# A change to a kernel

A Trainium2 kernel in Tile for eight cores. Each change is traced through the code before it is run; then its result is given, and at the end why.

## The reference

~~~python
import math
import jax, jax.numpy as jnp
from jax import lax
import numpy as np
D_MODEL = 1024
BATCH = 1
SEQ = 1024
DEPTH = 1
PLE_DIM = 256
WIDTH_A = 1024
CONV_A = 3
WIDTH_B = 1024
CONV_B = 31
N_GROUPS = 4
EXPERTS_PER_GROUP = 8
N_EXPERTS = N_GROUPS * EXPERTS_PER_GROUP
TOP_K_IN_GROUP = 2
D_EXPERT = 512
ROW_BLOCK = 128
EPS = 1e-6
IN_COLS = 3 * WIDTH_A + 2 * WIDTH_B + 2 * D_MODEL
kernel_name = "hybrid_conv_conformer_hiermoe_ple"
def rmsnorm(x, g):
    xf = x.astype(jnp.float32)
    y = xf * lax.rsqrt(jnp.mean(xf * xf, axis=-1, keepdims=True) + EPS)
    return (y * g.astype(jnp.float32)).astype(x.dtype)
def layernorm(x, g, b):
    xf = x.astype(jnp.float32)
    mu = jnp.mean(xf, axis=-1, keepdims=True)
    var = jnp.mean(jnp.square(xf - mu), axis=-1, keepdims=True)
    y = (xf - mu) * lax.rsqrt(var + EPS)
    return (y * g.astype(jnp.float32) + b.astype(jnp.float32)).astype(x.dtype)
def causal_dwconv(u, w):
    k, c = w.shape
    return lax.conv_general_dilated(
        u, w.astype(u.dtype)[:, None, :], window_strides=(1,), padding=[(k - 1, 0)],
        dimension_numbers=("NWC", "WIO", "NWC"), feature_group_count=c)
def token_mixer(h, w_in, conv_a_w, w_out_a, conv_b_w, conv_b_b, ln_b_g, ln_b_b, w_out_b, b_gate, w_o):
    proj = h @ w_in
    cuts = [WIDTH_A, 2 * WIDTH_A, 3 * WIDTH_A, 3 * WIDTH_A + WIDTH_B, 3 * WIDTH_A + 2 * WIDTH_B]
    a_b, a_c, a_x, c_val, c_gate, gates = jnp.split(proj, cuts, axis=-1)
    y_a = (a_b * causal_dwconv(a_c * a_x, conv_a_w)) @ w_out_a
    u = c_val * jax.nn.sigmoid(c_gate)
    u = causal_dwconv(u, conv_b_w) + conv_b_b
    u = jax.nn.silu(layernorm(u, ln_b_g, ln_b_b))
    y_b = u @ w_out_b
    g = jax.nn.sigmoid(gates + b_gate)
    g_a, g_b = jnp.split(g, 2, axis=-1)
    return (g_a * y_a + g_b * y_b) @ w_o
def hierarchical_moe(h, w_rg, b_rg, w_re, b_re, w_gate, w_up, w_down):
    bsz, seq, d = h.shape
    t = bsz * seq
    hf = h.reshape(t, d)
    g_logits = (hf @ w_rg + b_rg).astype(jnp.float32)
    g_prob = jax.nn.softmax(g_logits, axis=-1)
    grp = jnp.argmax(g_logits, axis=-1).astype(jnp.int32)
    p_grp = jnp.take_along_axis(g_prob, grp[:, None], axis=-1)
    e_logits = (hf @ w_re + b_re).astype(jnp.float32).reshape(t, N_GROUPS, EXPERTS_PER_GROUP)
    e_logits = jnp.take_along_axis(e_logits, grp[:, None, None], axis=1)[:, 0]
    top_v, top_i = lax.top_k(e_logits, TOP_K_IN_GROUP)
    gate_w = jax.nn.softmax(top_v, axis=-1) * p_grp
    expert_id = grp[:, None] * EXPERTS_PER_GROUP + top_i.astype(jnp.int32)
    n_assign = t * TOP_K_IN_GROUP
    flat_e = expert_id.reshape(n_assign)
    flat_w = gate_w.reshape(n_assign)
    order = jnp.argsort(flat_e)
    sorted_e = flat_e[order]
    tok = order // TOP_K_IN_GROUP
    counts = jnp.bincount(flat_e, length=N_EXPERTS)
    padded = (counts + ROW_BLOCK - 1) // ROW_BLOCK * ROW_BLOCK
    start = jnp.cumsum(counts) - counts
    pad_end = jnp.cumsum(padded)
    pad_start = pad_end - padded
    dest = pad_start[sorted_e] + (jnp.arange(n_assign, dtype=jnp.int32) - start[sorted_e])
    n_blocks = -(-(n_assign + N_EXPERTS * (ROW_BLOCK - 1)) // ROW_BLOCK)
    buf = jnp.zeros((n_blocks * ROW_BLOCK, d), hf.dtype).at[dest].set(hf[tok])
    block_start = jnp.arange(n_blocks, dtype=jnp.int32) * ROW_BLOCK
    block_expert = jnp.minimum(jnp.searchsorted(pad_end, block_start, side="right"), N_EXPERTS - 1)
    def expert_block(args):
        xb, e = args
        a = xb @ w_gate[e]
        b = xb @ w_up[e]
        return (jax.nn.silu(a) * b) @ w_down[e]
    y_buf = lax.map(expert_block, (buf.reshape(n_blocks, ROW_BLOCK, d), block_expert)).reshape(-1, d)
    y = y_buf[dest] * flat_w[order][:, None].astype(hf.dtype)
    out = jax.ops.segment_sum(y, tok, num_segments=t)
    return out.reshape(bsz, seq, d)
def setup_float32(seed: int = 0) -> dict:
    key = jax.random.key(0)
    ks = jax.random.split(key, 32)
    n = lambda k, shape, s: jax.random.normal(k, shape, jnp.float32) * s
    L, D = DEPTH, D_MODEL
    return {
        "x": n(ks[0], (BATCH, SEQ, D), 1.0),
        "p": n(ks[1], (DEPTH, BATCH, SEQ, PLE_DIM), 1.0),
        "mix_norm_g": 1.0 + n(ks[2], (L, D), 0.02),
        "w_in": n(ks[3], (L, D, IN_COLS), D ** -0.5),
        "conv_a_w": n(ks[4], (L, CONV_A, WIDTH_A), CONV_A ** -0.5),
        "w_out_a": n(ks[5], (L, WIDTH_A, D), WIDTH_A ** -0.5),
        "conv_b_w": n(ks[6], (L, CONV_B, WIDTH_B), CONV_B ** -0.5),
        "conv_b_b": n(ks[7], (L, WIDTH_B), 0.02),
        "ln_b_g": 1.0 + n(ks[8], (L, WIDTH_B), 0.02),
        "ln_b_b": n(ks[9], (L, WIDTH_B), 0.02),
        "w_out_b": n(ks[10], (L, WIDTH_B, D), WIDTH_B ** -0.5),
        "b_gate": n(ks[11], (L, 2 * D), 0.02),
        "w_o": n(ks[12], (L, D, D), D ** -0.5),
        "ffn_norm_g": 1.0 + n(ks[13], (L, D), 0.02),
        "w_router_group": n(ks[14], (L, D, N_GROUPS), D ** -0.5),
        "b_router_group": n(ks[15], (L, N_GROUPS), 0.01),
        "w_router_expert": n(ks[16], (L, D, N_EXPERTS), D ** -0.5),
        "b_router_expert": n(ks[17], (L, N_EXPERTS), 0.01),
        "w_exp_gate": n(ks[18], (L, N_EXPERTS, D, D_EXPERT), D ** -0.5),
        "w_exp_up": n(ks[19], (L, N_EXPERTS, D, D_EXPERT), D ** -0.5),
        "w_exp_down": n(ks[20], (L, N_EXPERTS, D_EXPERT, D), D_EXPERT ** -0.5),
        "ple_norm_g": 1.0 + n(ks[21], (L, D), 0.02),
        "w_ple_gate": n(ks[22], (L, D, D), D ** -0.5),
        "w_ple_proj": n(ks[23], (L, PLE_DIM, D), PLE_DIM ** -0.5),
        "final_norm_g": 1.0 + n(ks[24], (D,), 0.02),
    }
def reference_float32(x, p, mix_norm_g, w_in, conv_a_w, w_out_a, conv_b_w, conv_b_b, ln_b_g, ln_b_b,
              w_out_b, b_gate, w_o, ffn_norm_g, w_router_group, b_router_group, w_router_expert,
              b_router_expert, w_exp_gate, w_exp_up, w_exp_down, ple_norm_g, w_ple_gate, w_ple_proj,
              final_norm_g):
    for i in range(DEPTH):
        h = rmsnorm(x, mix_norm_g[i])
        x = x + token_mixer(h, w_in[i], conv_a_w[i], w_out_a[i], conv_b_w[i], conv_b_b[i],
                            ln_b_g[i], ln_b_b[i], w_out_b[i], b_gate[i], w_o[i])
        h = rmsnorm(x, ffn_norm_g[i])
        x = x + hierarchical_moe(h, w_router_group[i], b_router_group[i], w_router_expert[i],
                                 b_router_expert[i], w_exp_gate[i], w_exp_up[i], w_exp_down[i])
        hp = rmsnorm(x, ple_norm_g[i])
        x = x + jax.nn.sigmoid(hp @ w_ple_gate[i]) * (p[i] @ w_ple_proj[i])
    return rmsnorm(x, final_norm_g)
_drawn_inputs = setup_float32
def setup_float32(seed=0):
    import zlib
    import numpy as np
    out = dict(_drawn_inputs(seed))
    spreads = {}
    factors = {'conv_b_b': 3.19,
     'ln_b_g': 4.443,
     'ln_b_b': 10.896,
     'b_gate': 4.237,
     'b_router_group': 64.0,
     'b_router_expert': 20.176,
     'ple_norm_g': 64.0,
     'final_norm_g': 8.122,
     'ffn_norm_g': 3.361}
    for name, (base, spread) in spreads.items():
        noise = np.random.default_rng([zlib.crc32(name.encode()), seed]).standard_normal(out[name].shape)
        drawn = base * np.exp(spread * noise) if base else spread * noise
        out[name] = __import__('jax').numpy.asarray(drawn.astype(out[name].dtype))
    for name, factor in factors.items():
        out[name] = (out[name] * factor).astype(out[name].dtype)
    return out
def setup_inputs():
    return {k: jnp.asarray(v).astype(jnp.bfloat16) for k, v in setup_float32(0).items()}
def reference(**inputs):
    out = reference_float32(**{k: v.astype(jnp.float32) for k, v in inputs.items()})
    return jax.tree.map(lambda v: v.astype(jnp.bfloat16), out)
~~~

## The kernel

This version passes the check below. Parts that the changes do not touch are left out, as marked.

~~~python
import concourse.bass as bass
import concourse.tile as tile
from concourse import mybir
F32 = mybir.dt.float32
I32 = mybir.dt.int32
F16 = mybir.dt.float16
BF = mybir.dt.bfloat16
ALU = mybir.AluOpType
ACTF = mybir.ActivationFunctionType
AX = mybir.AxisListType
GROUPS = [list(range(8))]
MESH8 = ("core_a", "core_b", "hbm")
# ... lines 13 to 19 left out
def kernel(tc, ins, outs):
    nc = tc.nc
    out = outs[0]
    V, S, G, PE = nc.vector, nc.scalar, nc.gpsimd, nc.tensor
    pid = nc.partition_id()
    from contextlib import ExitStack
    es = ExitStack()
    with es:
        const = es.enter_context(tc.sbuf_pool(name="const", bufs=1))
        big = es.enter_context(tc.sbuf_pool(name="big", bufs=1))
        act = es.enter_context(tc.sbuf_pool(name="act", bufs=1))
        work = es.enter_context(tc.sbuf_pool(name="work", bufs=2))
        es2 = ExitStack()
        early = es2.enter_context(tc.sbuf_pool(name="early", bufs=1))
        ps = es.enter_context(tc.psum_pool(name="ps", bufs=3))
        psa = es.enter_context(tc.psum_pool(name="psa", bufs=1))
        dram = es.enter_context(tc.tile_pool(name="dram", bufs=1, space=bass.MemoryType.DRAM))
        x_d = ins["x"]
        idf = const.tile([128, 128], F32, name="idf")
        G.memset(idf[:], 0.0)
        G.affine_select(out=idf[:], in_=idf[:], compare_op=ALU.not_equal, fill=1.0, base=0,
                        pattern=[[-1, 128]], channel_multiplier=1)
        idb = const.tile([128, 128], BF, name="idb")
        V.tensor_copy(out=idb[:], in_=idf[:])
        onesf = const.tile([128, 128], F32, name="onesf")
        V.memset(onesf[:], 1.0)
        onesh = const.tile([128, 128], F16, name="onesh")
        V.memset(onesh[:], 1.0)
        onesb = const.tile([128, 128], BF, name="onesb")
        V.memset(onesb[:], 1.0)
        upb = const.tile([128, 128], BF, name="upb")
        G.affine_select(out=upb[:], in_=onesb[:], compare_op=ALU.is_ge, fill=0.0, base=0,
                        pattern=[[1, 128]], channel_multiplier=-1)
        iot = const.tile([128, 512], F16, name="iot")
        G.iota(iot[:], pattern=[[1, 512]], base=0, channel_multiplier=0, allow_small_or_imprecise_dtypes=True)
        V.memset(iot[:, 511:512], -5000.0)
        tok1 = const.tile([128, 8], F32, name="tok1")
        G.iota(tok1[:], pattern=[[128, 8]], base=1, channel_multiplier=1, allow_small_or_imprecise_dtypes=True)
        Hd = dram.tile([1024, 1024], BF, name="Hd")
        Yd = dram.tile([1024, 1024], BF, name="Yd")
        epst = const.tile([128, 1], F32, name="epst")
# ... lines 61 to 67 stand in the diff
        win = big.tile([128, 7, 8, 128], BF, name="win", tag="S3")
        w_in = ins["w_in"]
        def load_x(b):
            nc.sync.dma_start(out=xt[b], in_=x_d[0, b * 128:(b + 1) * 128, :])
        def load_w(part):
            nc.sync.dma_start(
                out=win[:, part, :, :],
                in_=w_in[0, :, bass.ds(pid * 128 + part * 1024, 128)].rearrange("(k p) c -> p k c", p=128))
        for b in range(4):
            load_x(b)
        load_w(4)
# ... lines 79 to 89 stand in the diff
        nc.gpsimd.dma_start(out=prm[6:14, :], in_=ins["ln_b_g"][0, :].rearrange("(k p) -> k p", p=128))
        nc.gpsimd.dma_start(out=prm[14:22, :], in_=ins["ln_b_b"][0, :].rearrange("(k p) -> k p", p=128))
        nc.sync.dma_start(out=prm[4:5, :], in_=ins["b_gate"][:, bass.ds(pid * 128, 128)])
        nc.sync.dma_start(out=prm[5:6, :], in_=ins["b_gate"][:, bass.ds(pid * 128 + 1024, 128)])
        for part in (1, 2, 0, 5, 6):
            load_w(part)
        wr = const.tile([128, 8, 36], BF, name="wr")
        nc.gpsimd.dma_start(out=wr[:, :, 0:4], in_=ins["w_router_group"][0, :, :].rearrange("(k p) c -> p k c", p=128))
        nc.gpsimd.dma_start(out=wr[:, :, 4:36], in_=ins["w_router_expert"][0, :, :].rearrange("(k p) c -> p k c", p=128))
        brb = const.tile([128, 36], BF, name="brb")
        nc.gpsimd.dma_start(out=brb[:, 0:4], in_=ins["b_router_group"][0:1, :].broadcast_to((128, 4)))
        nc.gpsimd.dma_start(out=brb[:, 4:36], in_=ins["b_router_expert"][0:1, :].broadcast_to((128, 32)))
        DEP = mybir.DependencyInfo(mybir.DependencyClass.Sync, mybir.DependencyReason.DATA)
        bulk = []
        def bload(out, in_):
            i = nc.sync.dma_start(out=out, in_=in_)
# ... lines 106 to 120 stand in the diff
        hhi = big.tile([128, 8, 1024], F16, name="hhi", tag="S0")
        hlo = big.tile([128, 8, 1024], F16, name="hlo", tag="S1")
        Rb = early.tile([128, 1024], F32, name="Rb")
        def load_t(hf, k):
            hs = slice(hf * 512, (hf + 1) * 512)
            tp = ps.tile([128, 512], BF, name="tp", tag="tp")
            for b in range(4):
                PE.transpose(tp[:, b * 128:(b + 1) * 128], xall[:, hf * 4 + b, k * 128:(k + 1) * 128], idb[:])
            S.activation(out=hhi[:, k, hs], in_=tp[:], func=ACTF.Copy, scale=gmix[:, k:k + 1])
            V.scalar_tensor_tensor(out=hlo[:, k, hs], in0=tp[:], scalar=gmix[:, k:k + 1],
                                   in1=hhi[:, k, hs], op0=ALU.mult, op1=ALU.subtract)
        def load_r(hf):
# ... lines 133 to 139 stand in the diff
                                           op0=ALU.mult, op1=ALU.mult, accum_out=ss[:, b:b + 1])
            return rstd_of(ss[:], "x", 4)
        def bcast_r(hf, r):
            pb = ps.tile([128, 512], F32, name="pb", tag="tp")
            for b in range(4):
                dg = work.tile([128, 128], F32, name="dg", bufs=2)
                V.tensor_scalar(out=dg[:], in0=idf[:], scalar1=r[:, b:b + 1], scalar2=None, op0=ALU.mult)
# ... lines 147 to 158 left out
        def proj(part, h, tag="mm", after=None):
            p_ = ps.tile([128, 512], F32, name=f"pj{part}", tag=tag, bufs=3)
            for k in range(8):
                PE.matmul(p_[:], win[:, part, k, :], hhi[:, k, h * 512:(h + 1) * 512], start=(k == 0), stop=False)
                PE.matmul(p_[:], win[:, part, k, :], hlo[:, k, h * 512:(h + 1) * 512], start=False, stop=(k == 7))
                if after:
                    after(k)
            return p_
        def scaled(p_, h, name):
# ... lines 168 to 180 stand in the diff
        def stack_u(h):
            lo, hi = (0, 539) if h == 0 else (539, UW)
            for c in range(4):
                for j in range(4):
# ... lines 185 to 201 left out
        def a2a(dst, src, pat, stream):
            with tc.collective(replica_groups=GROUPS, shared_outs=[dst], sems=1, stream=stream) as cc:
                (rs,) = cc.sems
                cc.remote_dma_broadcast_einops(dst, src, remote_sem=rs, rearrange=pat)
                cc.wait_inc(rs, 16, acquire=[dst])
        def allgather(dst, src, pat, stream):
            with tc.collective(replica_groups=GROUPS, shared_outs=[dst], sems=1, stream=stream) as cc:
                (rs,) = cc.sems
                cc.remote_dma_broadcast_einops(dst, src, remote_sem=rs, repeat=pat)
                cc.wait_inc(rs, 16, acquire=[dst])
# ... lines 212 to 221 left out
        def proj_g(h, js=(0, 1)):
            for j in js:
                tg = scaled(proj(5 + j, h), h, "tg")
                S.activation(out=sendG[:, 4 * h:4 * h + 4, j, :], in_=tg[:].rearrange("p (b t) -> p b t", t=128),
                             func=ACTF.Tanh, scale=0.5, bias=hbias[:, j:j + 1])
        recvA = early.tile([128, 8, 128], F32, name="recvA")
        recvG = early.tile([128, 8, 2, 128], F32, name="recvG")
        recvB = early.tile([128, 8, 128], F32, name="recvB")
        for k in range(8):
# ... lines 231 to 243 stand in the diff
        par = const.tile([128, 32], F32, name="par")
        V.tensor_copy(out=par[:], in_=pp[:])
# ... lines 246 to 259 stand in the diff
                               in0=wst[:].rearrange("p c m -> p (c m)").unsqueeze(2).broadcast_to((128, 32, 32)), scalar=0.5,
                               in1=dmask[:].unsqueeze(1).broadcast_to((128, 32, 32)), op0=ALU.mult, op1=ALU.mult)
        wbig = {}
        for n, tg_ in (("w_out_b", "S4"), ("w_out_a", "S5"), ("w_o", "S6")):
            wbig[n] = big.tile([128, 8, 1024], BF, name=n, tag=tg_)
            for q in range(4):
                bload(wbig[n][:, 2 * q:2 * q + 2, :], ins[n][0, q * 256:(q + 1) * 256, :].rearrange("(k p) c -> p k c", p=128))
# ... lines 267 to 273 left out
        S.activation(out=ucth[:], in_=recvB[:], func=ACTF.Copy)
# ... lines 275 to 280 left out
        V.tensor_scalar(out=mu[:], in0=pm[:], scalar1=1.0 / 1024, scalar2=None, op0=ALU.mult)
        dd = early.tile([128, 8, 128], F32, name="dd", tag="u2")
        V.tensor_tensor(out=dd[:], in0=recvB[:], in1=mu[:].unsqueeze(1).broadcast_to((128, 8, 128)), op=ALU.subtract)
        sqb = early.tile([128, 8, 128], F32, name="sqb", tag="sB")
        S.activation(out=sqb[:], in_=dd[:], func=ACTF.Square)
        proj_g(0, (0,))
        pv = psa.tile([128, 128], F32, name="pv", tag="ln")
        for r in range(8):
            PE.matmul(pv[:], onesf[:], sqb[:, r, :], start=(r == 0), stop=(r == 7))
# ... lines 290 to 309 stand in the diff
        nc.sync.dma_start(out=xown[:], in_=x_d[0, bass.ds(pid * 128, 128), :])
        pown = act.tile([128, 256], BF, name="pown")
        nc.sync.dma_start(out=pown[:], in_=ins["p"][0, 0, :, :])
        zt = work.tile([128, 1024], BF, name="zt", tag="w2k", bufs=5)
# ... lines 314 to 319 stand in the diff
            S.activation(out=hi[:], in_=src, func=ACTF.Copy)
            V.tensor_tensor(out=lo[:], in0=src, in1=hi[:], op=ALU.subtract)
            return hi, lo
        def ymat(w, hi, lo, hb):
            py = ps.tile([128, 4, 128], F32, name="py", tag="mm", bufs=3)
            for db in range(4):
# ... lines 326 to 331 left out
        S.activation(out=var[:], in_=pv[:], func=ACTF.Sqrt, scale=1.0 / 1024, bias=epst[:])
        rsb = work.tile([128, 128], F32, name="rsb", bufs=1)
        V.reciprocal(out=rsb[:], in_=var[:])
        V.tensor_tensor(out=dd[:], in0=dd[:], in1=rsb[:].unsqueeze(1).broadcast_to((128, 8, 128)), op=ALU.mult)
# ... lines 336 to 340 left out
        for hb in range(2):
            py = ymat("w_out_b", uh, ul, hb)
# ... lines 343 to 345 left out
        ml = early.tile([128, 8, 128], F16, name="mgl", tag="spl", bufs=2)
        mg = early.tile([128, 8, 128], F32, name="mg", tag="sA")
        for hb in range(2):
            hb4 = slice(hb * 4, hb * 4 + 4)
            V.scalar_tensor_tensor(out=yb[:, hb4, :], in0=recvG[:, hb4, 1, :], scalar=1.0, in1=yb[:, hb4, :], op0=ALU.add, op1=ALU.mult)
            py = ymat("w_out_a", sah, sal, hb)
            V.scalar_tensor_tensor(out=mg[:, hb4, :], in0=recvG[:, hb4, 0, :], scalar=1.0, in1=py[:], op0=ALU.add, op1=ALU.mult)
# ... lines 353 to 365 stand in the diff
            for r in range(4 * hb, 4 * hb + 4):
                for h in range(2):
                    PE.matmul(po[h][:], mh[:, r, :], wbig["w_o"][:, r, h * 512:(h + 1) * 512], start=(r == 0), stop=False)
                    PE.matmul(po[h][:], ml[:, r, :], wbig["w_o"][:, r, h * 512:(h + 1) * 512], start=False, stop=(r == 7))
        for h in range(2):
            V.scalar_tensor_tensor(out=x2[:, h * 512:(h + 1) * 512], in0=po[h][:], scalar=0.5, in1=xown[:, h * 512:(h + 1) * 512],
                                   op0=ALU.mult, op1=ALU.add)
        ms.__exit__(None, None, None)
# ... lines 374 to 400 stand in the diff
        V.tensor_scalar(out=ngm[:], in0=gm[:], scalar1=-1.0, scalar2=None, op0=ALU.mult)
        eg = work.tile([128, 4], F32, name="eg")
        gs = work.tile([128, 1], F32, name="gs")
        S.activation(out=eg[:], in_=lg[:, 0:4], func=ACTF.Exp, bias=ngm[:], accum_out=gs[:])
        pen = work.tile([128, 4], F32, name="pen")
        V.tensor_scalar(out=pen[:], in0=lg[:, 0:4], scalar1=gm[:], scalar2=-1e30, op0=ALU.is_lt, op1=ALU.mult)
        el = work.tile([128, 4, 8], F32, name="el")
        V.tensor_tensor(out=el[:], in0=lg[:, 4:36].rearrange("p (g e) -> p g e", e=8),
                        in1=pen[:].unsqueeze(2).broadcast_to((128, 4, 8)), op=ALU.add)
        elf = el[:].rearrange("p g e -> p (g e)")
        t8 = work.tile([128, 8], F32, name="t8")
        V.max(out=t8[:], in_=elf)
        nv1 = work.tile([128, 1], F32, name="nv1")
        V.tensor_scalar(out=nv1[:], in0=t8[:, 0:1], scalar1=-1.0, scalar2=None, op0=ALU.mult)
        ex = work.tile([128, 32], F32, name="ex")
        S.activation(out=ex[:], in_=elf, func=ACTF.Exp, bias=nv1[:])
        wm = work.tile([128, 32], F32, name="wm")
        den = work.tile([128, 1], F32, name="den")
        V.scalar_tensor_tensor(out=wm[:], in0=elf, scalar=t8[:, 1:2], in1=ex[:], op0=ALU.is_ge, op1=ALU.mult, accum_out=den[:])
        V.tensor_tensor(out=den[:], in0=den[:], in1=gs[:], op=ALU.mult)
        V.reciprocal(out=den[:], in_=den[:])
# ... lines 422 to 429 stand in the diff
        ptot = ps.tile([128, 32], F32, name="ptot", tag="tp")
        PE.matmul(ptot[:], onesb[:], Mf, start=True, stop=True)
        ppre = ps.tile([128, 32], F32, name="ppre", tag="tp")
        PE.matmul(ppre[:], upb[:], Mf, start=True, stop=True)
        tot = work.tile([128, 32], F32, name="tot")
        V.tensor_copy(out=tot[:], in_=ptot[:])
        incl = work.tile([128, 32], F32, name="incl")
# ... lines 437 to 442 stand in the diff
        for c in range(NCH):
            for w_, src in ((0, excl[0:1, 0:32:8]), (1, incl[0:1, 7:32:8])):
                V.tensor_scalar(out=ivf[:, w_, c, :], in0=src, scalar1=-511.0 * c, scalar2=0.0, op0=ALU.add, op1=ALU.max)
        V.tensor_scalar(out=ivf[:], in0=ivf[:], scalar1=511.0, scalar2=None, op0=ALU.min)
        V.tensor_tensor(out=ivf[:, 1], in0=ivf[:, 1], in1=ivf[:, 0], op=ALU.subtract)
# ... lines 448 to 479 stand in the diff
                slc = work.tile([128, 8], F32, name="slc")
                V.tensor_scalar(out=slc[:], in0=slot[:], scalar1=-511.0 * c, scalar2=None, op0=ALU.add)
            oh = late.tile([128, 8, 512], F16, name="oh", tag="oh")
            for b in range(8):
                V.tensor_scalar(out=oh[:, b, :], in0=iot[:], scalar1=slc[:, b:b + 1], scalar2=None, op0=ALU.is_equal)
            pi = ps.tile([128, 4, 4], F32, name="pi", tag="tp")
# ... lines 486 to 495 left out
            _, vn = nc.values_load_multi_w_load_instructions(iv[0:1, 12 + 4 * c:16 + 4 * c], engines=[ET.PE, ET.Activation, ET.DVE], min_val=1, max_val=511)
            _, vb = nc.values_load_multi_w_load_instructions(iv[0:1, 4 * c:4 * c + 4], engines=[ET.DVE, ET.Pool], min_val=0, max_val=511)
            for i in range(4):
# ... lines 499 to 506 left out
                else:
                    S.activation(out=hTs[:, :, i * 128:(i + 1) * 128], in_=tpx[:], func=ACTF.Copy)
            pes = [PE.shape_register(g) for g in range(4)]
            dvs = [V.shape_register(g) for g in range(4)]
            acs_ = [S.shape_register(g) for g in range(4)]
            for g in range(4):
                PE.move_shape([pes[g]], [[(1, vn[g])]])
                S.move_shape([acs_[g]], [[(1, vn[g])]])
# ... lines 515 to 550 stand in the diff
                    PE.transpose(tpo[:, k, :], yTs[:, k, i * 128:(i + 1) * 128], idb[:])
                yr = late.tile([128, 1024], BF, name="yr", tag="rw", bufs=4)
                if i % 2 == 0:
                    V.tensor_scalar(out=yr[:], in0=tpo[:].rearrange("p k t -> p (k t)"), scalar1=wsl[:, i:i + 1], scalar2=None, op0=ALU.mult)
                else:
                    S.activation(out=yr[:], in_=tpo[:].rearrange("p k t -> p (k t)"), func=ACTF.Copy, scale=wsl[:, i:i + 1])
                sc_ = G.indirect_dma_start(out=Yd[:, :], out_offset=bass.IndirectOffsetOnAxis(ap=idxs[:, i:i + 1], axis=0),
                                     in_=yr[:], in_offset=None, bounds_check=1023, oob_is_err=False)
                for o_ in scs:
# ... lines 560 to 572 stand in the diff
            for h in range(2):
                cc.remote_dma_broadcast_einops(Z[:, :, h * 512:(h + 1) * 512], Yd[:, h * 512:(h + 1) * 512],
# ... lines 575 to 582 stand in the diff
        pT = act.tile([128, 2, 128], BF, name="pT")
        V.tensor_copy(out=pT[:], in_=tpp[:])
        for h in range(2):
            for k in range(2):
                PE.matmul(pq[h][:], pT[:, k, :], wpp[:, k, h * 512:(h + 1) * 512], start=(k == 0), stop=(k == 1))
        ss3 = work.tile([128, 2], F32, name="ss3")
        hp = late.tile([128, 1024], BF, name="hp", tag="rw", bufs=4)
        hpT = late.tile([128, 8, 128], BF, name="hpT", tag="rw", bufs=4)
        junk = late.tile([128, 1024], BF, name="junk", tag="hE", bufs=2)
        for h in range(2):
            hs = slice(h * 512, (h + 1) * 512)
# ... lines 594 to 607 left out
        V.tensor_tensor(out=ss3s[:], in0=ss3[:, 0:1], in1=ss3[:, 1:2], op=ALU.add)
        r3 = rstd_of(ss3s[:], "p")
        r3h = work.tile([128, 1], F32, name="r3h")
        V.tensor_scalar(out=r3h[:], in0=r3[:], scalar1=0.5, scalar2=None, op0=ALU.mult)
        ss4 = work.tile([128, 2], F32, name="ss4")
        for h in range(2):
# ... lines 614 to 620 stand in the diff
            V.scalar_tensor_tensor(out=x2[:, hs], in0=tg[:], scalar=0.5, in1=x2[:, hs], op0=ALU.mult, op1=ALU.add)
            S.activation(out=junk[:, hs], in_=x2[:, hs], func=ACTF.Square, accum_out=ss4[:, h:h + 1])
        ss4s = work.tile([128, 1], F32, name="ss4s")
        V.tensor_tensor(out=ss4s[:], in0=ss4[:, 0:1], in1=ss4[:, 1:2], op=ALU.add)
        r4 = rstd_of(ss4s[:], "o")
        ofin = late.tile([128, 1024], BF, name="ofin", tag="rw", bufs=4)
        oall = big.tile([128, 8, 1024], BF, name="oall", tag="S0")
        with tc.collective(replica_groups=GROUPS, shared_outs=[oall[:]], sems=2, stream="O") as cc:
            for h in range(2):
                hs = slice(h * 512, (h + 1) * 512)
                V.scalar_tensor_tensor(out=ofin[:, hs], in0=x2[:, hs], scalar=r4[:], in1=gfin[:, hs], op0=ALU.mult, op1=ALU.mult)
                cc.remote_dma_broadcast_einops(oall[:, :, hs], ofin[:, hs], remote_sem=cc.sems[h], repeat="R p f -> S p R f")
            for h in range(2):
                cc.wait_inc(cc.sems[h], 16, acquire=[oall[:, :, h * 512:(h + 1) * 512]])
        for h in range(2):
            hs = slice(h * 512, (h + 1) * 512)
            nc.sync.dma_start(out=out[0, :, hs].rearrange("(r p) f -> p r f", p=128), in_=oall[:, :, hs])
~~~

## The check

Each version is built for the chip and then run in the instruction-level simulator with its race detector on. The run must end, and the outputs must be finite and agree with the reference within bounds. A version can fail by a data race, a semaphore race, a deadlock, NaN or inf, wrong values, a read of memory that it has not written, or a refusal by the build. The simulator fills memory that was never written with NaN and refuses most reads of bytes that still belong to an earlier tile. Tile gives a tile its slot at its first write; tiles of one tag take their slots in the order in which the code first writes them, while other ready work may be reordered; a deadlock over slots is found when the kernel is built.

## Change 1, to the kernel above

~~~diff
--- before.py
+++ after.py
@@ -61,7 +61,9 @@
         V.memset(epst[:], 1e-6)
         neghalf = const.tile([128, 1], F32, name="neghalf")
         V.memset(neghalf[:], -0.5)
-        prg = const.tile([8, 128], BF, name="prg")
+        prg = early.tile([8, 128], BF, name="prg")
+        prf = early.tile([8, 128], BF, name="prf")
+        nc.gpsimd.dma_start(out=prf[:], in_=ins["ffn_norm_g"][0, :].rearrange("(k p) -> k p", p=128))
         nc.scalar.dma_start(out=prg[:], in_=ins["mix_norm_g"][0, :].rearrange("(k p) -> k p", p=128))
         xall = big.tile([128, 8, 1024], BF, name="xall", tag="S2")
         xt = [xall[:, b, :] for b in range(8)]
@@ -79,11 +81,11 @@
         load_w(3)
         for b in range(4, 8):
             load_x(b)
-        crow = early.tile([8, 4, 128], BF, name="crow")
+        crow = early.tile([8, 4, 128], BF, name="crow", tag="sA")
         nc.vector.memset(crow[:], 0.0)
         nc.gpsimd.dma_start(out=crow[0:7, :, :], in_=ins["conv_b_w"][0, 0:28, :].rearrange("(m j) c -> m j c", j=4))
         nc.gpsimd.dma_start(out=crow[7:8, 0:3, :], in_=ins["conv_b_w"][0:1, 28:31, :])
-        prm = const.tile([32, 128], BF, name="prm")
+        prm = early.tile([32, 128], BF, name="prm")
         nc.vector.memset(prm[:], 0.0)
         nc.gpsimd.dma_start(out=prm[0:3, :], in_=ins["conv_a_w"][0, :, :])
         nc.gpsimd.dma_start(out=prm[3:4, :], in_=ins["conv_b_b"][:, :])
@@ -106,15 +108,21 @@
             if len(bulk) >= 3:
                 tc.add_manual_dep(i.ins, bulk[-3].ins.name, DEP, reason="at most three bulk loads in flight")
             bulk.append(i)
+        def keep_warm(n):
+            pw_ = psa.tile([128, 512], F32, name="pw_", tag="ln2")
+            for _ in range(n):
+                PE.matmul(pw_[:], onesh[:], iot[:], start=True, stop=True)
+        keep_warm(14)
         pq_ = ps.tile([128, 8], BF, name="pq_", tag="tp")
         PE.transpose(pq_[:], prg[:], idb[0:8, 0:8])
         gmix = const.tile([128, 8], F32, name="gmix")
         V.tensor_copy(out=gmix[:], in_=pq_[:])
+        pows = []
         def rstd_of(ss, name, n=1):
             ms = work.tile([128, n], F32, name=name + "m", tag=f"ms{n}")
             V.tensor_scalar(out=ms[:], in0=ss, scalar1=1.0 / 1024, scalar2=1e-6, op0=ALU.mult, op1=ALU.add)
             r = work.tile([128, n], F32, name=name + "r", tag=f"rs{n}")
-            G.tensor_tensor(out=r[:], in0=ms[:], in1=neghalf[:].broadcast_to((128, n)), op=ALU.pow)
+            pows.append(G.tensor_tensor(out=r[:], in0=ms[:], in1=neghalf[:].broadcast_to((128, n)), op=ALU.pow))
             return r
         ms = tc.manual_schedule(engines={mybir.EngineType.PE})
         ms.__enter__()
@@ -133,7 +141,7 @@
             ss = work.tile([128, 4], F32, name="ssx")
             for b in range(4):
                 sq = work.tile([128, 1024], BF, name="sq", tag="w2k", bufs=5)
-                if b % 2 == 0:
+                if hf == 0 and b % 2 == 0:
                     S.activation(out=sq[:], in_=xt[hf * 4 + b], func=ACTF.Square, accum_out=ss[:, b:b + 1])
                 else:
                     V.scalar_tensor_tensor(out=sq[:], in0=xt[hf * 4 + b], scalar=1.0, in1=xt[hf * 4 + b],
@@ -168,13 +176,11 @@
             t = work.tile([128, 512], F32, name=name, tag="w2k", bufs=5)
             V.tensor_tensor(out=t[:], in0=p_[:], in1=Rb[:, h * 512:(h + 1) * 512], op=ALU.mult)
             return t
-        def cgate(h):
-            return proj(4, h)
-        def proj_u(h, pcg):
+        def proj_u(h, pcg, pcv):
             us = slice(30 + h * 512, 30 + (h + 1) * 512)
             th = scaled(pcg, h, "th")
             S.activation(out=th[:], in_=th[:], func=ACTF.Tanh, scale=0.5)
-            tv = scaled(proj(3, h), h, "tv")
+            tv = scaled(pcv, h, "tv")
             V.scalar_tensor_tensor(out=tv[:], in0=th[:], scalar=1.0, in1=tv[:], op0=ALU.add, op1=ALU.mult)
             S.activation(out=u2[:, 0, us], in_=tv[:], func=ACTF.Copy)
             V.tensor_tensor(out=u2[:, 1, us], in0=tv[:], in1=u2[:, 0, us], op=ALU.subtract)
@@ -231,13 +237,15 @@
             load_t(0, k)
         r0 = load_r(0)
         c0 = proj(4, 0, after=lambda k: load_t(1, k))
+        v0 = proj(3, 0)
         bcast_r(0, r0)
         r1 = load_r(1)
-        proj_u(0, c0)
+        proj_u(0, c0, v0)
         stack_u(0)
-        c1_ = cgate(1)
+        c1_ = proj(4, 1)
         bcast_r(1, r1)
-        proj_u(1, c1_)
+        v1 = proj(3, 1)
+        proj_u(1, c1_, v1)
         stack_u(1)
         pp = ps.tile([128, 32], BF, name="pp", tag="tp")
         PE.transpose(pp[:], prm[:], idb[0:32, 0:32])
@@ -246,14 +254,20 @@
         hbias = const.tile([128, 2], F32, name="hbias")
         V.tensor_scalar(out=hbias[:], in0=par[:, 4:6], scalar1=0.5, scalar2=None, op0=ALU.mult)
         LNG, LNB = 6, 14
-        cro = early.tile([8, 4, 4, 32], BF, name="cro")
+        cro = early.tile([8, 4, 4, 32], BF, name="cro", tag="sB")
         V.tensor_copy(out=cro[:], in_=crow[:].rearrange("m j (c i) -> m c j i", c=4))
+        pf_ = ps.tile([128, 8], BF, name="pf_", tag="tp")
+        PE.transpose(pf_[:], prf[:], idb[0:8, 0:8])
+        gffT = const.tile([128, 8], F32, name="gffT")
+        V.tensor_copy(out=gffT[:], in_=pf_[:])
+        wrf = const.tile([128, 8, 36], F32, name="wrf")
+        V.tensor_tensor(out=wrf[:], in0=wr[:], in1=gffT[:].unsqueeze(2).broadcast_to((128, 8, 36)), op=ALU.mult)
         pw = ps.tile([128, 4, 8], BF, name="pw", tag="tp")
         for c in range(4):
             PE.transpose(pw[:, c, :], cro[:, c, :, :].rearrange("m j i -> m (j i)"), idb[0:8, 0:8])
-        wst = const.tile([128, 4, 8], BF, name="wst")
+        wst = early.tile([128, 4, 8], BF, name="wst")
         V.tensor_copy(out=wst[:], in_=pw[:])
-        dmask = const.tile([128, 32], F32, name="dmask")
+        dmask = early.tile([128, 32], F32, name="dmask")
         V.tensor_reduce(out=dmask[:], in_=idf[:].rearrange("p (j i) -> p i j", i=32), axis=AX.X, op=ALU.add)
         ws = early.tile([128, 4, 8, 32], F16, name="ws")
         V.scalar_tensor_tensor(out=ws[:].rearrange("p c m i -> p (c m) i"),
@@ -290,20 +304,6 @@
         proj_g(0, (1,))
         proj_g(1)
         a2a(recvG[:].rearrange("p r i t -> p r (i t)"), sendG[:].rearrange("p r i t -> p r (i t)"), "R P S F -> S P R F", "G")
-        wgu, wdn = [], []
-        for e in range(4):
-            wt = big.tile([128, 2, 8, 512], BF, name=f"wgu{e}", tag=f"S{(2, 3, 0, 1)[e]}")
-            for j, n in enumerate(("w_exp_gate", "w_exp_up")):
-                for q in range(2):
-                    bload(wt[:, j, 4 * q:4 * q + 4, :],
-                          ins[n][0, bass.ds(pid + 8 * e, 1), 512 * q:512 * q + 512, :].rearrange("o (k p) c -> p (o k) c", p=128))
-            wgu.append(wt)
-        gff = const.tile([128, 1024], BF, name="gff")
-        nc.sync.dma_start(out=gff[:], in_=ins["ffn_norm_g"][0:1, :].broadcast_to((128, 1024)))
-        gple = const.tile([128, 1024], BF, name="gple")
-        nc.sync.dma_start(out=gple[:], in_=ins["ple_norm_g"][0:1, :].broadcast_to((128, 1024)))
-        gfin = const.tile([128, 1024], BF, name="gfin")
-        nc.sync.dma_start(out=gfin[:], in_=ins["final_norm_g"][:].unsqueeze(0).broadcast_to((128, 1024)))
         wpp = act.tile([128, 2, 1024], BF, name="wpp")
         nc.sync.dma_start(out=wpp[:], in_=ins["w_ple_proj"][0, :, :].rearrange("(k p) c -> p k c", p=128))
         xown = act.tile([128, 1024], BF, name="xown")
@@ -314,6 +314,22 @@
         G.memset(zt[:], 0.0)
         for q in range(4):
             bload(Yd[q * 256:(q + 1) * 256, :].rearrange("(b p) n -> p b n", p=128), zt[:].unsqueeze(1).broadcast_to((128, 2, 1024)))
+        wgu, wdn = [], []
+        def load_gu(wt, e):
+            for j, n in enumerate(("w_exp_gate", "w_exp_up")):
+                for q in range(2):
+                    bload(wt[:, j, 4 * q:4 * q + 4, :],
+                          ins[n][0, bass.ds(pid + 8 * e, 1), 512 * q:512 * q + 512, :].rearrange("o (k p) c -> p (o k) c", p=128))
+        for e in range(4):
+            wt = big.tile([128, 2, 8, 512], BF, name=f"wgu{e}", tag=f"S{(2, 3, 0, 1)[e]}")
+            load_gu(wt, e)
+            wgu.append(wt)
+        gff = const.tile([128, 1024], BF, name="gff")
+        nc.sync.dma_start(out=gff[:], in_=ins["ffn_norm_g"][0:1, :].broadcast_to((128, 1024)))
+        gple = const.tile([128, 1024], BF, name="gple")
+        nc.sync.dma_start(out=gple[:], in_=ins["ple_norm_g"][0:1, :].broadcast_to((128, 1024)))
+        gfin = const.tile([128, 1024], BF, name="gfin")
+        nc.sync.dma_start(out=gfin[:], in_=ins["final_norm_g"][:].unsqueeze(0).broadcast_to((128, 1024)))
         def split(src, nm):
             hi = early.tile([128, 8, 128], F16, name=nm + "h", tag="sph", bufs=2)
             lo = early.tile([128, 8, 128], F16, name=nm + "l", tag="spl", bufs=2)
@@ -353,13 +369,16 @@
             V.tensor_tensor(out=mg[:, hb4, :], in0=mg[:, hb4, :], in1=yb[:, hb4, :], op=ALU.add)
             S.activation(out=mh[:, hb4, :], in_=mg[:, hb4, :], func=ACTF.Copy)
             V.tensor_tensor(out=ml[:, hb4, :], in0=mg[:, hb4, :], in1=mh[:, hb4, :], op=ALU.subtract)
-        for q in range(2):
+        def load_down(q, dep=None):
             wt = big.tile([128, 2, 4, 1024], BF, name=f"wdn{q}", tag=f"S{4 + q}")
             for j in range(2):
                 for u in range(2):
                     bload(wt[:, j, 2 * u:2 * u + 2, :],
                           ins["w_exp_down"][0, bass.ds(pid + 8 * (2 * q + j), 1), 256 * u:256 * u + 256, :].rearrange("o (k p) c -> p (o k) c", p=128))
+                    if dep is not None:
+                        tc.add_manual_dep(bulk[-1].ins, dep.ins.name, DEP, reason="behind the exchanges")
             wdn.append(wt)
+        load_down(0)
         x2 = act.tile([128, 1024], F32, name="x2")
         po = [ps.tile([128, 512], F32, name="po", tag="mm", bufs=3) for h in range(2)]
         for hb in range(2):
@@ -374,27 +393,31 @@
         es2.close()
         late = es.enter_context(tc.sbuf_pool(name="late", bufs=1))
         junk = late.tile([128, 1024], BF, name="junk", tag="hE", bufs=2)
-        ss2 = work.tile([128, 1], F32, name="ss2")
-        S.activation(out=junk[:], in_=x2[:], func=ACTF.Square, accum_out=ss2[:])
-        r2 = rstd_of(ss2[:], "f")
-        h2 = late.tile([128, 1024], F32, name="h2", tag="ah", bufs=2)
-        V.scalar_tensor_tensor(out=h2[:], in0=x2[:], scalar=r2[:], in1=gff[:], op0=ALU.mult, op1=ALU.mult)
+        ss2 = work.tile([128, 2], F32, name="ss2")
+        x2T = late.tile([128, 8, 128], F32, name="x2T", tag="ah", bufs=2)
+        for h in range(2):
+            S.activation(out=junk[:, h * 512:(h + 1) * 512], in_=x2[:, h * 512:(h + 1) * 512], func=ACTF.Square, accum_out=ss2[:, h:h + 1])
+            tq = ps.tile([128, 4, 128], F32, name="tq", tag="tp")
+            for k in range(4):
+                PE.transpose(tq[:, k, :], x2[:, (h * 4 + k) * 128:(h * 4 + k + 1) * 128], idf[:])
+            if h == 0:
+                V.tensor_copy(out=x2T[:, 0:4, :], in_=tq[:])
+            else:
+                S.activation(out=x2T[:, 4:8, :], in_=tq[:], func=ACTF.Copy)
+        ss2s = work.tile([128, 1], F32, name="ss2s")
+        V.tensor_tensor(out=ss2s[:], in0=ss2[:, 0:1], in1=ss2[:, 1:2], op=ALU.add)
+        r2 = rstd_of(ss2s[:], "f")
         h2b = late.tile([128, 1024], BF, name="h2b", tag="rw", bufs=4)
-        S.activation(out=h2b[:], in_=h2[:], func=ACTF.Copy)
-        h2T = late.tile([128, 8, 128], F32, name="h2T", tag="ah", bufs=2)
-        for hb in range(2):
-            tq = ps.tile([128, 4, 128], F32, name="tq", tag="mm")
-            for k in range(4):
-                PE.transpose(tq[:, k, :], h2[:, (hb * 4 + k) * 128:(hb * 4 + k + 1) * 128], idf[:])
-            V.tensor_copy(out=h2T[:, hb * 4:hb * 4 + 4, :], in_=tq[:])
-        allgather(Hd[:], h2b[:], "R p f -> S (R p) f", "H")
-        wrf = late.tile([128, 8, 36], F32, name="wrf", tag="hE", bufs=2)
-        V.tensor_copy(out=wrf[:], in_=wr[:])
-        pr = ps.tile([128, 36], F32, name="pr", tag="mm")
+        V.scalar_tensor_tensor(out=h2b[:], in0=x2[:], scalar=r2[:], in1=gff[:], op0=ALU.mult, op1=ALU.mult)
+        Gall = act.tile([128, 8, 4], F32, name="Gall")
+        ces = ExitStack()
+        cc = ces.enter_context(tc.collective(replica_groups=GROUPS, shared_outs=[Hd[:], Gall[:]], sems=2, stream="H"))
+        cc.remote_dma_broadcast_einops(Hd[:], h2b[:], remote_sem=cc.sems[0], repeat="R p f -> S (R p) f")
+        pr = ps.tile([128, 36], F32, name="pr", tag="tp")
         for k in range(8):
-            PE.matmul(pr[:], h2T[:, k, :], wrf[:, k, :], start=(k == 0), stop=(k == 7))
+            PE.matmul(pr[:], x2T[:, k, :], wrf[:, k, :], start=(k == 0), stop=(k == 7))
         lg = work.tile([128, 36], F32, name="lg")
-        V.tensor_tensor(out=lg[:], in0=pr[:], in1=brb[:], op=ALU.add)
+        V.scalar_tensor_tensor(out=lg[:], in0=pr[:], scalar=r2[:], in1=brb[:], op0=ALU.mult, op1=ALU.add)
         gm = work.tile([128, 1], F32, name="gm")
         V.reduce_max(out=gm[:], in_=lg[:, 0:4], axis=AX.X)
         ngm = work.tile([128, 1], F32, name="ngm")
@@ -422,8 +445,12 @@
         Gw = act.tile([128, 8, 4], F32, name="Gw")
         V.tensor_scalar(out=Gw[:].rearrange("p e g -> p g e"), in0=wm[:].rearrange("p (g e) -> p g e", e=8),
                         scalar1=den[:], scalar2=None, op0=ALU.mult)
-        Gall = act.tile([128, 8, 4], F32, name="Gall")
-        a2a(Gall[:], Gw[:], "R P S F -> S P R F", "W")
+        sdum = work.tile([128, 1], F32, name="sdum")
+        S.activation(out=sdum[:], in_=ex[:, 0:1], func=ACTF.Silu)
+        cc.remote_dma_broadcast_einops(Gall[:], Gw[:], remote_sem=cc.sems[1], rearrange="R P S F -> S P R F")
+        cc.wait_inc(cc.sems[1], 16, acquire=[Gall[:]])
+        cc.wait_inc(cc.sems[0], 16, acquire=[Hd[:]])
+        ces.close()
         Mgb = work.tile([128, 4, 8], BF, name="Mgb")
         V.tensor_scalar(out=Mgb[:], in0=Gall[:].rearrange("p b g -> p g b"), scalar1=0.0, scalar2=None, op0=ALU.is_gt)
         Mf = Mgb[:].rearrange("p g b -> p (g b)")
@@ -437,6 +464,17 @@
         V.tensor_tensor_scan(out=incl[:], data0=onesf[:, 0:32], data1=tot[:], initial=0.0, op0=ALU.mult, op1=ALU.add)
         excl = work.tile([128, 32], F32, name="excl")
         V.tensor_tensor(out=excl[:], in0=incl[:], in1=tot[:], op=ALU.subtract)
+        slot = work.tile([128, 8], F32, name="slot")
+        V.tensor_tensor(out=excl[:], in0=excl[:], in1=ppre[:], op=ALU.add)
+        V.tensor_tensor(out=excl[:], in0=excl[:], in1=Mf, op=ALU.mult)
+        V.tensor_reduce(out=slot[:], in_=excl[:].rearrange("p (g b) -> p b g", g=4), axis=AX.X, op=ALU.add)
+        V.tensor_scalar(out=slot[:], in0=slot[:], scalar1=-1.0, scalar2=None, op0=ALU.add)
+        gsum = work.tile([128, 8], F32, name="gsum")
+        V.tensor_reduce(out=gsum[:], in_=Gall[:], axis=AX.X, op=ALU.add)
+        vals = work.tile([128, 8, 4], F16, name="vals")
+        V.tensor_copy(out=vals[:, :, 0], in_=tok1[:])
+        V.tensor_copy(out=vals[:, :, 1], in_=gsum[:])
+        V.tensor_tensor(out=vals[:, :, 2], in0=gsum[:], in1=vals[:, :, 1], op=ALU.subtract)
         NCH = 3
         ivf = work.tile([1, 2, NCH, 4], F32, name="ivf")
         iv = act.tile([1, 2 * NCH * 4 + 1], I32, name="iv")
@@ -448,32 +486,23 @@
         V.tensor_scalar(out=ivf[:, 1], in0=ivf[:, 1], scalar1=1.0, scalar2=None, op0=ALU.max)
         V.tensor_copy(out=iv[:, 0:24], in_=ivf[:].rearrange("p w c g -> p (w c g)"))
         V.tensor_copy(out=iv[:, 24:25], in_=incl[0:1, 31:32])
-        slot = work.tile([128, 8], F32, name="slot")
-        V.tensor_tensor(out=excl[:], in0=excl[:], in1=ppre[:], op=ALU.add)
-        V.tensor_tensor(out=excl[:], in0=excl[:], in1=Mf, op=ALU.mult)
-        V.tensor_reduce(out=slot[:], in_=excl[:].rearrange("p (g b) -> p b g", g=4), axis=AX.X, op=ALU.add)
-        V.tensor_scalar(out=slot[:], in0=slot[:], scalar1=-1.0, scalar2=None, op0=ALU.add)
-        gsum = work.tile([128, 8], F32, name="gsum")
-        V.tensor_reduce(out=gsum[:], in_=Gall[:], axis=AX.X, op=ALU.add)
-        vals = work.tile([128, 8, 4], F16, name="vals")
-        V.tensor_copy(out=vals[:, :, 0], in_=tok1[:])
-        V.tensor_copy(out=vals[:, :, 1], in_=gsum[:])
-        V.tensor_tensor(out=vals[:, :, 2], in0=gsum[:], in1=vals[:, :, 1], op=ALU.subtract)
         ET = mybir.EngineType
         hTs = late.tile([128, 8, 1024], BF, name="hTs")
-        for k in range(8):
-            (V if k < 5 else S).memset(hTs[:, k, 512:1024], 0.0) if k < 5 else S.activation(
-                out=hTs[:, k, 512:1024], in_=onesb[:, 0:1].broadcast_to((128, 512)), func=ACTF.Copy, scale=0.0)
         Pm = [ps.tile([128, 512], F32, name=f"Pm{q}", tag="mm") for q in range(3)]
         Pm += [psa.tile([128, 512], F32, name=f"Pl{q}", tag="ln" if q == 0 else "ln2") for q in range(2)]
         SG = [work.tile([128, 2, 512], BF, name=f"SG{q}", tag="w2k", bufs=5) for q in range(3)]
-        for t_ in SG:
-            G.memset(t_[:], 0.0)
         cnt = [0, 0]
         def pbank():
             cnt[0] += 1
             return Pm[cnt[0] % 5]
+        with tc.issue_after(pows[-1].ins):
+            for k in range(8):
+                G.memset(hTs[:, k, 512:1024], 0.0)
+            for t_ in SG:
+                G.memset(t_[:], 0.0)
         yTs = big.tile([128, 8, 1024], BF, name="yTs", tag="S6")
+        for k in range(8):
+            G.memset(yTs[:, k, 0:512], 0.0)
         def chunk(c):
             slc = slot
             if c:
@@ -515,36 +544,59 @@
                 V.move_shape([dvs[g]], [[(1, vn[g])]])
             yE = late.tile([128, 8, 512], BF, name="yE", tag="oh")
             V.memset(yE[:], 0.0)
-            for g in range(4):
-                hE = late.tile([128, 8, 512], BF, name="hE", tag="hE", bufs=2)
-                (V if g < 2 else G).tensor_copy(out=hE[:], in_=hTs[:, :, bass.ds(vb[g], 512)])
+            hEs, ahs = {}, {}
+            def window(g):
+                if c == 0 and g == 0:
+                    hEs[g] = hTs
+                    return
+                hEs[g] = late.tile([128, 8, 512], BF, name="hE", tag="hE", bufs=2)
+                hx = (V if g < 2 else G).tensor_copy(out=hEs[g][:], in_=hTs[:, :, bass.ds(vb[g], 512)])
+                if c == 0 and g == 1:
+                    load_down(1, hx)
+            def gate_up(g):
+                hE = hEs[g]
                 ah = late.tile([128, 4, 512], BF, name="ah", tag="ah", bufs=2)
+                ahs[g] = ah
                 for ft in range(4):
                     pg = pbank()
                     for k in range(8):
                         PE.matmul(pg[:].shape_from_register(pes[g]), wgu[g][:, 0, k, ft * 128:(ft + 1) * 128],
-                                  hE[:, k, :].shape_from_register(pes[g]), start=(k == 0), stop=(k == 7))
+                                  hE[:, k, 0:512].shape_from_register(pes[g]), start=(k == 0), stop=(k == 7))
                     sg = SG[ft % 3]
                     S.activation(out=sg[:, 0, :].shape_from_register(acs_[g]), in_=pg[:].shape_from_register(acs_[g]), func=ACTF.Silu)
                     pu = pbank()
                     for k in range(8):
                         PE.matmul(pu[:].shape_from_register(pes[g]), wgu[g][:, 1, k, ft * 128:(ft + 1) * 128],
-                                  hE[:, k, :].shape_from_register(pes[g]), start=(k == 0), stop=(k == 7))
+                                  hE[:, k, 0:512].shape_from_register(pes[g]), start=(k == 0), stop=(k == 7))
                     if ft % 2 == 0:
                         V.tensor_copy(out=sg[:, 1, :].shape_from_register(dvs[g]), in_=pu[:].shape_from_register(dvs[g]))
                     else:
                         S.activation(out=sg[:, 1, :].shape_from_register(acs_[g]), in_=pu[:].shape_from_register(acs_[g]), func=ACTF.Copy)
                     V.tensor_tensor(out=ah[:, ft, :], in0=sg[:, 0, :], in1=sg[:, 1, :], op=ALU.mult)
+            def down(g):
+                ah = ahs[g]
+                yo = yTs if (c == 0 and g == 0) else yE
                 for db in range(8):
                     py = pbank()
                     for ft in range(4):
                         PE.matmul(py[:].shape_from_register(pes[g]), wdn[g // 2][:, g % 2, ft, db * 128:(db + 1) * 128],
                                   ah[:, ft, :].shape_from_register(pes[g]), start=(ft == 0), stop=(ft == 3))
                     if db % 2 == 0:
-                        V.tensor_copy(out=yE[:, db, :].shape_from_register(dvs[g]), in_=py[:].shape_from_register(dvs[g]))
+                        V.tensor_copy(out=yo[:, db, 0:512].shape_from_register(dvs[g]), in_=py[:].shape_from_register(dvs[g]))
                     else:
-                        S.activation(out=yE[:, db, :].shape_from_register(acs_[g]), in_=py[:].shape_from_register(acs_[g]), func=ACTF.Copy)
-                V.tensor_copy(out=yTs[:, :, bass.ds(vb[g], 512)], in_=yE[:])
+                        S.activation(out=yo[:, db, 0:512].shape_from_register(acs_[g]), in_=py[:].shape_from_register(acs_[g]), func=ACTF.Copy)
+                    if yo is yE and db % 4 == 3:
+                        V.tensor_copy(out=yTs[:, db - 3:db + 1, bass.ds(vb[g], 512)], in_=yE[:, db - 3:db + 1, :])
+            for g in range(4):
+                window(g)
+            gate_up(0)
+            gate_up(1)
+            down(0)
+            gate_up(2)
+            down(1)
+            gate_up(3)
+            down(2)
+            down(3)
             for i in range(4):
                 tpo = ps.tile([128, 8, 128], BF, name="tpo", tag="tp")
                 for k in range(8):
@@ -560,13 +612,23 @@
                     tc.declare_no_dep(sc_.ins, o_.ins, reason="every token has at most one slot on this core")
                 scs.append(sc_)
         scs = []
+        mse = tc.manual_schedule(engines={mybir.EngineType.PE})
+        mse.__enter__()
         chunk(0)
+        mse.__exit__(None, None, None)
+        wpg = wgu[0][:].rearrange("p j k c -> p (j k c)").rearrange("p (k c) -> p k c", c=1024)
+        def load_ple():
+            for q in range(4):
+                bload(wpg[:, 2 * q:2 * q + 2, :], ins["w_ple_gate"][0, q * 256:(q + 1) * 256, :].rearrange("(k p) c -> p k c", p=128))
+        load_ple()
         total = nc.values_load(iv[0:1, 24:25], min_val=0, max_val=1024)
         with tc.If(total > 511):
+            load_gu(wgu[0], 0)
             scs = []
             chunk(1)
             scs = []
             chunk(2)
+            load_ple()
         Z = big.tile([128, 8, 1024], BF, name="Z", tag="S3")
         pq = [psa.tile([128, 512], F32, name=f"pq{h}", tag="ln" if h == 0 else "ln2") for h in range(2)]
         with tc.collective(replica_groups=GROUPS, shared_outs=[Z[:]], sems=2, stream="Z") as cc:
@@ -575,8 +637,6 @@
                                                remote_sem=cc.sems[h], rearrange="R (S p) f -> S p R f")
             for h in range(2):
                 cc.wait_inc(cc.sems[h], 16, acquire=[Z[:, :, h * 512:(h + 1) * 512]])
-        wbig["w_ple_gate"] = big.tile([128, 8, 1024], BF, name="wpleg", tag="S2")
-        nc.sync.dma_start(out=wbig["w_ple_gate"][:], in_=ins["w_ple_gate"][0, :, :].rearrange("(k p) c -> p k c", p=128))
         tpp = ps.tile([128, 2, 128], BF, name="tpp", tag="tp")
         for k in range(2):
             PE.transpose(tpp[:, k, :], pown[:, k * 128:(k + 1) * 128], idb[:])
@@ -614,7 +674,7 @@
             hs = slice(h * 512, (h + 1) * 512)
             pg = ps.tile([128, 512], F32, name="pgg", tag="mm")
             for k in range(8):
-                PE.matmul(pg[:], hpT[:, k, :], wbig["w_ple_gate"][:, k, hs], start=(k == 0), stop=(k == 7))
+                PE.matmul(pg[:], hpT[:, k, :], wpg[:, k, hs], start=(k == 0), stop=(k == 7))
             tg = work.tile([128, 512], F32, name="tg", tag="w2k", bufs=5)
             S.activation(out=tg[:], in_=pg[:], func=ACTF.Tanh, scale=r3h[:])
             V.scalar_tensor_tensor(out=tg[:], in0=tg[:], scalar=1.0, in1=pq[h][:], op0=ALU.add, op1=ALU.mult)
~~~

### Trace

1. The hunks in order.
 - `prg`, `prm`, `wst`, `dmask` move from `const` to `early`; new `prf` (8x128 BF, `early`); `crow` takes tag `sA`, `cro` tag `sB`.
 - `keep_warm(14)`: matmuls into `pw_`, psa tag `ln2`.
 - `rstd_of` records its pow instructions in `pows`; `load_r` moves its hf=1 squares to the vector engine.
 - `proj_u` takes a ready `pcv`; PE order becomes c0, v0, c1_, v1 (tag `mm`, 3 banks).
 - `pf_` (tag `tp`), `gffT`, and `wrf` scaled by the norm gain.
 - The wgu, gff, gple and gfin loads move behind the Yd zeroing; `load_down(0)` runs early and `load_down(1, hx)` runs from `chunk`.
 - The router works on `x2T`, with `r2` applied afterwards; one collective carries both Hd and Gall on two semaphores; `sdum` is added.
 - The `slot`/`gsum`/`vals` block moves ahead of `ivf`.
 - The memsets of hTs, SG and yTs go to G; `chunk` is split into `window`, `gate_up` and `down`; `wpg` reuses the storage of `wgu[0]`.

2. Parameter tiles. `prf` is filled by a DMA, then read by `PE.transpose(pf_[:], prf[:], idb[0:8, 0:8])`. `prm` is read by the `pp` transpose, and `wst`/`dmask` feed `ws`. All these readers precede `es2.close()`. `crow` is last read by the copy into `cro`, and `cro` by the four `pw` transposes. The visible later users of tags `sA` and `sB` are `mg` and `sqb`, both first written later. Any other user of these tags sits in left-out lines.

3. `keep_warm`. Both operands, `onesh` and `iot`, are F16 and were written above; entry 511 of `iot` is -5000, finite. The output is 512 fp32, 2 KiB, exactly one bank, and each matmul has start and stop. Nothing reads `pw_`. Closed.

4. Do four `proj` results in three `mm` banks block PE? c0, v0 and c1_ take three. v1 needs c0 free, which `scaled(pcg, 0, "th")` gives once `bcast_r(0, r0)` has filled `Rb`. On PE that broadcast is issued before c1_, so no wait points forward. The banks total tp 3 + mm 3 + ln + ln2 = 8, which fits. Closed.

5. Router algebra. `wrf` is wr[p,k,c]·gffT[p,k], and gffT[p,k] is gain[k·128+p], the same (k p) split as `wr`. `x2T[:, k, :]` is the transpose of columns k·128 onward of x2. Then lg = r2·(x2 @ wrf) + brb, which equals the reference logits. The only PSUM tensor input of the `lg` instruction is `pr`. Values hold.

6. Joint collective. Hd lands under `cc.sems[0]` and Gall under `cc.sems[1]`; each wait is for 16 and acquires its own buffer. Two transfers in flight on one semaphore would be the case the Trainium skill's DMA page warns of; here each has its own. The `O` collective already holds compute inside its context. No stray increment is visible.

7. Late loads. `load_down(1, hx)` is reached at c=0, g=1 and appends `wdn[1]` before `down(2)` indexes it. Its added dependency is on a vector copy that precedes all expert matmuls needing it. `load_ple()` overwrites the `wgu[0]` storage after `gate_up(0)`; in the rare branch `load_gu(wgu[0], 0)` restores it and `load_ple()` comes again. The view 2·8·512 = 8192 = 8·1024 fits. Closed.

8. Tile rotation in `chunk(0)`. `hE` has two buffers: windows 1 and 2 take them, and window 3, on G, waits for `gate_up(1)`. PE does not need window 3 before `gate_up(3)`. `ah`: g=0 and g=1 fill two slots, g=2 follows `down(0)`, g=3 follows `down(1)`. No cycle. `hTs[:, k, 512:1024]`, `SG` and `yTs[:, k, 0:512]` are zeroed by G, and `yE` by V, so full-width reads see defined bytes.

9. The moved slot block. After `excl = incl - tot`, the new order runs
 `V.tensor_tensor(out=excl[:], in0=excl[:], in1=ppre[:], op=ALU.add)`
 `V.tensor_tensor(out=excl[:], in0=excl[:], in1=Mf, op=ALU.mult)`
 in place. Does anything still need the old `excl`? The unchanged loop after it reads `((0, excl[0:1, 0:32:8]), (1, incl[0:1, 7:32:8]))` to build `ivf`. Before the change this loop stood ahead of the in-place updates; now it stands behind them. The name is not rebound, so Tile orders the read after both writes: no race, just a different value.

10. Real numbers for step 9. Columns are g·8+b, so columns 0, 8, 16, 24 on partition 0 are token 0 against the core's four experts. Suppose the expert loads are 60, 70, 50, 80. The old values give starts 0, 60, 130, 180. The new value is (start + ppre)·Mf. Token 0 chooses two experts of one group, which live on two cores. On the other six cores Mf is 0 in all four columns, so the starts become 0, 0, 0, 0. On a chosen core one column becomes start + 1, because `upb` with `is_ge` makes `ppre` inclusive, and the other three become 0.

11. Consequences in `chunk(0)`. `ivf[:, 1] = ivf[:, 1] - ivf[:, 0]` now gives counts 60, 130, 180, 260 instead of 60, 70, 50, 80. All lie within 1 to 511, so the register loads meet their bounds. vb is 0 for each g. `window(g)` copies `hTs[:, :, bass.ds(0, 512)]` for g = 1, 2, 3. `down(0)` writes yTs columns 0 to 59; `down(1)`, `down(2)` and `down(3)` each copy all 512 columns of `yE` onto `yTs[..., bass.ds(0, 512)]`. The last write wins: columns 0 to 259 all hold expert 3's output, so slots 0 to 179 get the wrong expert's weights. `slot` itself is still correct, so tokens are gathered and scattered properly with the wrong results.

12. Is the error small or masked? About three quarters of the assignments on six cores use another expert's weights, with an independent result. The gain on h is about 3.4, so expert outputs are not small against x before the last norms. No printed line restores `excl`; lines 486 to 495 and 499 to 506 are left out, but they follow the computation of `iv`. `iv[:, 24:25]` uses `incl`, so the branch is unaffected. All values stay finite.

13. Weighing. Build, slots, banks, semaphores and initialised bytes show no fault in the printed lines. The overwritten `excl` is certain on every schedule and damages most routed tokens. The expected outcome is a run that ends with finite outputs that disagree with the reference.

Verdict before the run: it gives wrong values (chance of passing: 3 in 100).

### Result

The version gave wrong values.

~~~text
AssertionError: relative error 8.307489e-01 > 2e-2
assert 0.8307488789429016 < 0.02
~~~

## Trying a fix

Step 9 found this fault: the message's relative error 8.307489e-01 against 2e-2 follows from `ivf` reading the masked `excl`. The moved block must leave `excl` intact; `tot`, with no later printed reader, can take the masked sums, keeping the new order and adding no tile.

~~~diff
--- before.py
+++ after.py
@@ -466,7 +466,7 @@
         V.tensor_tensor(out=excl[:], in0=incl[:], in1=tot[:], op=ALU.subtract)
         slot = work.tile([128, 8], F32, name="slot")
-        V.tensor_tensor(out=excl[:], in0=excl[:], in1=ppre[:], op=ALU.add)
-        V.tensor_tensor(out=excl[:], in0=excl[:], in1=Mf, op=ALU.mult)
-        V.tensor_reduce(out=slot[:], in_=excl[:].rearrange("p (g b) -> p b g", g=4), axis=AX.X, op=ALU.add)
+        V.tensor_tensor(out=tot[:], in0=excl[:], in1=ppre[:], op=ALU.add)
+        V.tensor_tensor(out=tot[:], in0=tot[:], in1=Mf, op=ALU.mult)
+        V.tensor_reduce(out=slot[:], in_=tot[:].rearrange("p (g b) -> p b g", g=4), axis=AX.X, op=ALU.add)
         V.tensor_scalar(out=slot[:], in0=slot[:], scalar1=-1.0, scalar2=None, op0=ALU.add)
         gsum = work.tile([128, 8], F32, name="gsum")
~~~

`ivf` again receives the exclusive starts, so `vb` and `vn` match the slots and each window holds its own expert's rows. `slot` keeps its arithmetic. `tot` has the same shape and type, and its last reader, the subtraction into `excl`, comes first. No space is added. The remaining risk is a second numerical fault, in the split `chunk` or the reused `wgu[0]`, that the large error hid; the printed lines show none. Chance of passing: 90 in 100.

The patched version passed the check.

The run confirms that keeping `excl` intact for the `ivf` loop cures the fault; nothing of the change is given up, since the slot block still stands ahead of `ivf`. The run does not show whether the arm under `total > 511` was entered, and the patched version was not run on a chip.

## Why change 1 failed

Tile orders a read and a write of the same bytes of a tile as they are traced, so a read placed behind an in-place update sees the new contents, and no race is there to report. Before the change the loop that fills `ivf` stood ahead of the two updates, and that order alone protected it. A chip would compute the same wrong values, since the arithmetic itself is wrong.

The trace in hindsight. The forecast of wrong values was right. Step 9 decided it, and steps 10 and 11 carry the arithmetic.

Step 11 does not state its reach: its four counts and "vb is 0 for each g" hold for the six cores with zero starts, not for the two cores that token 0 chose, where by step 10 one column is start + 1. Its "columns 0 to 259 all hold expert 3's output, so slots 0 to 179 get the wrong expert's weights" fails on those two only if token 0's expert there is expert 3; otherwise expert 3 still has start 0 and count 260 and is copied last.

Step 8's "No cycle" is borne out: a deadlock over slots is found when the kernel is built, and this version was built and ran to the comparison of values. Steps 2 and 12 rested partly on left-out lines. The results settle both: no deadlock was reported, and the patched version, which only keeps `excl` intact at this place, shows that no left-out line restored it.

To carry over. When a block that updates a tile in place is moved, list every read of that tile, under any name or view, between the old place and the new one, and check which value each was meant to see.
